# A change to a kernel

A Trainium2 kernel in raw Bass. Each change is traced through the code before it is run; then its result is given, and at the end why.

## The inputs

From the reference program:

~~~python
D_MODEL = 1024
BATCH = 1
SEQ = 256
DEPTH = 1
GDN_HEADS = 4
GDN_DK = 128
GDN_DV = 128
ML_HEADS = 4
ML_DK = 128
ML_DV = 128
CONV_WIDTH = 4
CHUNK = 64
GATE_SOFTCAP = 15.0
N_EXPERTS = 32
TOP_K = 4
D_EXPERT = 1024
SWIGLU_LIMIT = 7.0
SWIGLU_ALPHA = 1.702
EXPERT_BLOCK = 256
NORM_EPS = 1e-6
GDN_QK = GDN_HEADS * GDN_DK
GDN_V = GDN_HEADS * GDN_DV
ML_QK = ML_HEADS * ML_DK
ML_V = ML_HEADS * ML_DV
IN_WIDTHS = (GDN_QK, GDN_QK, GDN_V, GDN_V, GDN_HEADS, GDN_HEADS,
             ML_QK, ML_QK, ML_V, ML_V, ML_HEADS, ML_HEADS,
             D_MODEL, D_MODEL)
D_IN = sum(IN_WIDTHS)
SPLIT_POINTS = [int(s) for s in np.cumsum(IN_WIDTHS)[:-1]]
kernel_name = "hybrid_gdn_mlstm_moe_block"
~~~

The reference program's inputs, by name, type and shape:

~~~text
x: float32 [1, 256, 1024]
norm_mix: float32 [1, 1024]
w_in: float32 [1, 1024, 6160]
gdn_conv: float32 [1, 4, 1536]
gdn_a_log: float32 [1, 4]
gdn_dt_bias: float32 [1, 4]
gdn_norm: float32 [1, 128]
ml_conv: float32 [1, 4, 1024]
ml_b_i: float32 [1, 4]
ml_b_f: float32 [1, 4]
ml_norm: float32 [1, 512]
w_up_gdn: float32 [1, 512, 1024]
w_up_ml: float32 [1, 512, 1024]
w_out: float32 [1, 1024, 1024]
norm_ffn: float32 [1, 1024]
w_router: float32 [1, 1024, 32]
b_router: float32 [1, 32]
w_gate_up: float32 [1, 32, 1024, 2048]
b_gate_up: float32 [1, 32, 2048]
w_down: float32 [1, 32, 1024, 1024]
b_down: float32 [1, 32, 1024]
norm_final: float32 [1024]
~~~

## The kernel

This version passes the check below. Parts that the changes do not touch are left out, as marked.

~~~python
from contextlib import ExitStack
import concourse.bass as bass
from concourse import mybir
F32 = mybir.dt.float32
I32 = mybir.dt.int32
U32 = mybir.dt.uint32
ALU = mybir.AluOpType
ACT = mybir.ActivationFunctionType
AX = mybir.AxisListType
P = 128
GATE_SOFTCAP = 15.0
SWIGLU_LIMIT = 7.0
SWIGLU_ALPHA = 1.702
TOP_K = 4
NORM_EPS = 1e-6
# ... lines 16 to 21 stand in the diff
                  ml_b_i, ml_b_f, ml_norm, w_up_gdn, w_up_ml, w_out, norm_ffn, w_router,
                  b_router, w_gate_up, b_gate_up, w_down, b_down, norm_final, out):
    _, S, D = x.shape
    E = w_router.shape[2]
    FE = w_down.shape[2]
    H = gdn_a_log.shape[1]
    DH = gdn_norm.shape[1]
    T = S // P
    KC = D // P
# ... lines 31 to 37 stand in the diff
    c_ga = 4 * width
    c_gb = c_ga + H
    c_mq = c_gb + H
    c_mk, c_mv, c_mo = c_mq + width, c_mq + 2 * width, c_mq + 3 * width
    c_mi = c_mq + 4 * width
    c_gg = c_mi + 2 * H
    c_gm = c_gg + D
    PW = PIECE // KC
    in_cols = [c + PW * i for c, n in ((c_gq, 2), (c_gk, 2), (c_mq, 2), (c_mk, 2), (c_gv, 2), (c_mv, 2),
                                       (c_gz, 2), (c_mo, 2), (c_gg, 4), (c_gm, 4)) for i in range(n)]
    N_IN = len(in_cols)
    CONV_PIECES, NAT_FIRST, GATE_FIRST = 10, 10, 16
    UP_FIRST = N_IN
# ... lines 51 to 57 stand in the diff
        sems = {}
        def sem(name):
# ... lines 60 to 66 stand in the diff
        cvg = sb("cvg", [P, 3 * HC, S])
# ... lines 68 to 84 stand in the diff
        ub = lt[:, 2:4, :, :].rearrange("p h t i -> p (h t) i")
        st = ltm[:, 0:2, :, :].rearrange("p h t i -> p (h t) i")
        om = hn[:, 0, :].rearrange("p (t c) -> p t c", t=T)
        og = hn[:, 1, :].rearrange("p (t c) -> p t c", t=T)
        scr = cvm[:, 2 * HC - 2:2 * HC, :].rearrange("p a s -> p (a s)")
        ident = sb("ident", [P, P])
        triu = sb("triu", [P, P])
        striu = sb("striu", [P, P])
        ones = sb("ones", [P, P])
# ... lines 94 to 97 left out
        wsc = sb("wsc", [P, KC, 4 * H])
# ... lines 99 to 101 left out
        mnorm = sb("mnorm", [P, width])
        fnorm = sb("fnorm", [P, D])
        brt = sb("brt", [P, E])
        wr = sb("wr", [P, KC, E])
# ... lines 106 to 116 left out
        rows = sb("rows", [2 * H, S])
        arow = sb("arow", [H, S])
        cmrow = sb("cmrow", [H, S])
# ... lines 120 to 123 left out
        lg = sb("lg", [P, T, E])
# ... lines 125 to 127 left out
        g4 = sb("g4", [P, T, TOP_K])
        gsum = sb("gsum", [P, T])
        eiota = sb("eiota", [P, E])
        siota = sb("siota", [P, SLOTS])
# ... lines 132 to 144 stand in the diff
        B = [b[:, :] for b in bank] + [bank45[:, 0, :], bank45[:, 1, :], bank67[:, 0, :], bank67[:, 1, :]]
        onehot = decay[:, 0, :, :]
        weighted = decay[:, 1, :, :]
# ... lines 148 to 153 left out
        glu_u = cvm[:, 2:4, :].rearrange("p a s -> p (a s)")
        glu_s = cvm[:, 4:6, :].rearrange("p a s -> p (a s)")
        ysb = vb[:, :, :, :].rearrange("p h t i -> p (h t i)")
# ... lines 157 to 166 stand in the diff
        up_v = [w.rearrange("l (k p) c -> p (l k) c", p=P) for w in (w_up_ml, w_up_gdn)]
# ... lines 168 to 216 stand in the diff
        @block.gpsimd
        def _(pool):
            n = [0]
            def link(ins):
                n[0] += 1
                ins.then_inc(sem("pool_step"), 1)
                pool.wait_ge(sem("pool_step"), n[0])
            link(pool.memset(ident[:, :], 0.0))
            pool.affine_select(out=ident[:, :], in_=ident[:, :], compare_op=ALU.not_equal, fill=1.0, base=0,
                               pattern=[[-1, P]], channel_multiplier=1).then_inc(sem("ident_ready"), 1)
            link(pool.memset(ones[:, :], 1.0))
            pool.affine_select(out=triu[:, :], in_=ones[:, :], compare_op=ALU.is_ge, fill=0.0, base=0,
                               pattern=[[1, P]], channel_multiplier=-1).then_inc(sem("masks_ready"), 1)
            pool.affine_select(out=striu[:, :], in_=ones[:, :], compare_op=ALU.is_ge, fill=0.0, base=-1,
                               pattern=[[1, P]], channel_multiplier=-1).then_inc(sem("masks_ready"), 1)
            link(pool.memset(level[:, :, :], 0.0))
            for m, s in enumerate(LEVELS):
                v = level[:, m, :].rearrange("p (b h r) -> p b h r", h=2, r=s)[:, :, 1, :]
                link(pool.memset(v, -1.0))
                link(pool.affine_select(out=v, in_=v, compare_op=ALU.is_ge, fill=0.0, base=0,
                                        pattern=[[-2 * s, P // (2 * s)], [0, s]], channel_multiplier=1))
                pool.affine_select(out=v, in_=v, compare_op=ALU.is_ge, fill=0.0, base=s - 1,
                                   pattern=[[2 * s, P // (2 * s)], [0, s]],
                                   channel_multiplier=-1).then_inc(sem("levels_ready"), 1)
            pool.iota(eiota[:, :], [[1, E]], base=0, channel_multiplier=0,
                      allow_small_or_imprecise_dtypes=True).then_inc(sem("tables_ready"), 1)
# ... lines 243 to 254 stand in the diff
                dst = B[6 + j % 2]
                landed(pe, j)
                if 2 <= j <= CONV_PIECES + 1:
# ... lines 258 to 264 stand in the diff
                            lhs, rhs = hT[:, k, c * P:(c + 1) * P], w[:, k, :]
                        else:
                            lhs, rhs = w[:, k, c * P:(c + 1) * P], hT[:, k, :]
                        mm = pe.matmul(dst[:, c * S:(c + 1) * S], lhs, rhs, start=(k == 0), stop=(k == KC - 1))
                mm.then_inc(sem("piece_done"), 1)
            def transposes(src, banks, signal):
                for i, s in enumerate(src):
                    mm = pe.transpose(B[banks[i // 4]][:, (i % 4) * P:(i % 4 + 1) * P], s, ident[:, :])
                    if i % 4 == 3 or i == len(src) - 1:
# ... lines 274 to 289 left out
            pe.transpose(B[4][:, 0:96], prm[:, :], ident[0:96, 0:96]).then_inc(sem("prm_turned"), 1)
            for t in range(T):
                pe.wait_ge(sem("hn_ready"), t + 1)
                transposes([hn[:, t, k * P:(k + 1) * P] for k in range(KC)], [2 * t, 2 * t + 1], "h_turned")
            pe.wait_ge(sem("scal_loaded"), 32)
            pe.wait_ge(sem("hT_ready"), 2 * T)
            for t in range(T):
                for k in range(KC):
                    mm = pe.matmul(B[5][:, t * 4 * H:(t + 1) * 4 * H], hT[:, k, t * P:(t + 1) * P], wsc[:, k, :],
                                   start=(k == 0), stop=(k == KC - 1))
# ... lines 300 to 305 left out
            pe.matmul(B[5][:, 64 + 2 * H:64 + 4 * H], triu[:, :], g8[:, 1, :], start=True, stop=False,
                      skip_group_check=True)
            pe.matmul(B[5][:, 64 + 3 * H:64 + 4 * H], ones[:, :], g8[:, 0, H:2 * H], start=False, stop=True,
                      skip_group_check=True)
            pe.matmul(B[5][:, 96:96 + H], ones[:, :], g8[:, 0, 0:H], start=True, stop=True,
                      skip_group_check=True).then_inc(sem("cum_done"), 1)
            proj(2)
            pe.wait_ge(sem("row_source_ready"), 1)
            for t in range(T):
                pe.transpose(B[5][0:2 * H, 128 + t * P:128 + (t + 1) * P], rowsrc[:, t, :], ident[:, :])
            for t in range(T):
                mm = pe.transpose(B[4][0:H, 128 + t * P:128 + (t + 1) * P], acol[:, t, :], ident[:, :])
# ... lines 318 to 320 left out
            for i in range(HC):
                mm = pe.matmul(B[2 + i // 2][:, (i % 2) * S:(i % 2 + 1) * S], ones[:, :], attn[:, i, :, :],
# ... lines 323 to 325 left out
            for t in range(T):
                mm = pe.transpose(B[5][:, 480 + t * H:480 + (t + 1) * H], cmrow[:, t * P:(t + 1) * P], ident[0:H, 0:H])
            mm.then_inc(sem("runmax_turned"), 1)
            def spread(src, first, banks, signal):
                n = src.shape[0]
# ... lines 331 to 374 left out
            for h in range(H):
                pe.matmul(B[2 + h][:, 0:S], cvm[:, HC + h, 0:P], cvm[:, h, :], start=True, stop=True)
                pe.matmul(B[2 + h][:, S:S + P], cvm[:, HC + h, P:S], cvm[:, h, P:S], start=True,
# ... lines 378 to 383 left out
            pe.wait_ge(sem("conv_silu"), 3 * HC + 2 * HC)
            transposes([cvg[:, 2 * HC + h, t * P:(t + 1) * P] for h in range(H) for t in range(T)], (0, 1), "v_turned")
# ... lines 386 to 400 left out
            for t in range(T):
                for h in range(H):
                    for j in range(t + 1):
                        w = pt[:, h, t + j, :]
                        pe.matmul(B[2 + t][:, h * P:(h + 1) * P], w, mv_s[:, j, h * DH:(h + 1) * DH],
                                  start=(j == 0), stop=(j == t))
            for t in range(T):
                for h in range(H):
                    for j in range(t + 1):
                        mm = pe.matmul(B[4][:, t * H + h:t * H + h + 1], pt[:, h, t + j, :], ones[:, 0:1],
# ... lines 411 to 428 left out
            chunk_products(0, "u0_done", lambda h: (invT[:, h, 0, :], vb[:, h, 0, :]))
# ... lines 430 to 432 left out
            chunk_products(4, "o0_done", lambda h: (attn[:, h, 0, :], ua[:, h, :]))
            def lift(i):
                j = UP_FIRST + i
                landed(pe, j)
                if i == 0:
                    pe.wait_ge(sem("proj_taken"), N_IN - CONV_PIECES)
# ... lines 439 to 445 stand in the diff
                                       src[:, k, :], start=(k == 0), stop=(k == HC - 1))
                mm.then_inc(sem("piece_done"), 1)
            pe.wait_ge(sem("omT_ready"), 1)
# ... lines 449 to 454 left out
            chunk_products(0, "u1_done", lambda h: (invT[:, h, 1, :], ub[:, h, :]))
            pe.wait_ge(sem("u1_ready"), 1)
            pe.wait_ge(sem("omT_ready"), 1)
            chunk_products(2, "au_done", lambda h: (attn[:, h, 1, :], ua[:, h, :]))
            pe.wait_ge(sem("og_ready"), 1)
            transposes([og[:, t, h * P:(h + 1) * P] for h in range(H) for t in range(T)], (4, 5), "og_turned")
            pe.wait_ge(sem("ogT_ready"), 1)
            lift(2)
            lift(3)
            pe.wait_ge(sem("lift_taken"), 4)
# ... lines 465 to 471 stand in the diff
                            kk = 2 * i + k
                            mm = pe.matmul(B[2 * t + n], gate_g[:, kk, t * P:(t + 1) * P], w[:, k, n * HALF:(n + 1) * HALF],
                                           start=(kk == 0), stop=(kk == KC - 1))
                mm.then_inc(sem("piece_done"), 1)
            for t in range(T):
                pe.wait_ge(sem("h2_ready"), t + 1)
                transposes([hn[:, t, k * P:(k + 1) * P] for k in range(KC)], [4 + 2 * t, 5 + 2 * t], "h2_turned")
            pe.wait_ge(sem("h2T_ready"), 2 * T)
            pe.wait_ge(sem("tail_params"), 16 * 5)
            for k in range(KC):
                mm = pe.matmul(B[0][0:E, 0:S], wr[:, k, :], hT[:, k, :], start=(k == 0), stop=(k == KC - 1))
            mm.then_inc(sem("logitsT_done"), 1)
            pe.wait_ge(sem("logitsT_ready"), 1)
            for t in range(T):
                mm = pe.transpose(B[1][:, t * E:(t + 1) * E], eq_rows[:, t * P:(t + 1) * P], ident[0:E, 0:E])
            mm.then_inc(sem("logits_done"), 1)
# ... lines 488 to 497 stand in the diff
            mm.then_inc(sem("gates_turned"), 1)
            def gather(n):
                pe.wait_ge(sem("onehot_ready"), 2 * T * (n + 1) if isinstance(n, int) else n * (2 * T) + 2 * T)
                for b in range(2):
                    if isinstance(n, int):
# ... lines 503 to 505 left out
                    for k in range(KC // 2 * b, KC // 2 * (b + 1)):
# ... lines 507 to 510 left out
            def gate_up(n, e, local):
                pe.wait_ge(sem("xT_ready"), n * 2 + 2)
                pe.wait_ge(sem("picked_ready"), n * 2 + 2)
                if e == 0:
                    if not isinstance(n, int):
                        pe.wait_ge(sem("gu_taken"), n * 2)
                else:
                    pe.wait_ge(sem("gu_taken"), n * 2 + 1)
                for half in range(2):
                    for side in range(2):
                        at = side * FE + half * HALF
# ... lines 522 to 536 stand in the diff
                pe.wait_ge(sem("turned_copied"), n * 2)
                pe.wait_ge(sem("xT_ready"), n * 2)
                for i in range(0, 8, 2):
                    landed_in_pair(pe, n, local + i)
                    landed_in_pair(pe, n, local + i + 1)
                    for k in range(2):
                        block_ = i + k
                        col = (block_ % 4) * P + (block_ // 4) * SLOTS
# ... lines 545 to 551 stand in the diff
                                    mm.then_inc(sem("piece_done"), 1)
            def turn_act(n, e):
                pe.wait_ge(sem("act_ready"), n * 2 + (e + 1))
                for c in range(4):
                    mm = pe.transpose(B[6 + e][:, c * P:(c + 1) * P], act[:, e, c * P:(c + 1) * P], ident[:, :])
                mm.then_inc(sem("act_turned"), 1)
            def turn_weighted(n):
                pe.wait_ge(sem("weighted_ready"), n * (2 * T) + 2 * T)
                for t in range(T):
                    mm = pe.transpose(B[6][:, t * P:(t + 1) * P], weighted[:, t, :], ident[:, :])
                mm.then_inc(sem("weighted_turned"), 1)
            def scatter(n):
                pe.wait_ge(sem("y_copied"), n * 2)
                pe.wait_ge(sem("scat_ready"), n)
                for t in range(T):
                    for half in range(2):
                        mm = pe.matmul(B[2 * t + half], scat[:, t, :], ysb[:, half * HALF:(half + 1) * HALF],
# ... lines 569 to 585 stand in the diff
                pe.wait_ge(sem("onehot_ready"), n * (2 * T) + 4 * T)
                for b in (1, 0):
                    if b == 0:
                        pe.wait_ge(sem("turned_copied"), n * 2 + 1)
                    for k in range(KC // 2 * b, KC // 2 * (b + 1)):
# ... lines 591 to 593 left out
                    mm.then_inc(sem("gathered"), 1)
                pe.wait_ge(sem("xT_ready"), n * 2 + 3)
                turn_act(n, 1)
# ... lines 597 to 602 stand in the diff
                down(n, 8)
                gate_up(n, 1, 16)
# ... lines 605 to 608 left out
            pe.wait_ge(sem("scat_ready"), last)
            down(last, 0)
            pe.wait_ge(sem("y_copied"), last * 2)
            for t in range(T):
                for half in range(2):
                    mm = pe.matmul(B[2 * t + half], scat[:, t, :], ysb[:, half * HALF:(half + 1) * HALF],
                                   start=False, stop=True, skip_group_check=True)
            mm.then_inc(sem("sums_done"), 1)
        @block.vector
        def _(dve):
            steps = [0]
            def link(ins):
                steps[0] += 1
                ins.then_inc(sem("dve_step"), 1)
                dve.wait_ge(sem("dve_step"), steps[0])
            def signal(ins, name):
                ins.then_inc(sem(name), 1)
            def bc(ap, shape):
                return ap.to_broadcast(shape)
            dve.wait_ge(sem("x_squared"), T)
            link(dve.tensor_scalar(ss[:, 0:T], ss[:, 0:T], 1.0 / D, NORM_EPS, ALU.mult, ALU.add))
# ... lines 630 to 644 left out
            signal(dve.tensor_tensor(pre[:, :, :], B[5][:, 0:T * 4 * H].rearrange("p (t c) -> p t c", t=T),
                                     bc(sbias[:, :].unsqueeze(1), [P, T, 4 * H]), ALU.add), "pre_ready")
# ... lines 647 to 654 left out
            def conv(j):
                for c in range(2):
                    i = 2 * j + c
                    if i < 2 * HC:
                        dst, col, stride = cvg[:, i, :], i, 3 * HC
                    elif i < 4 * HC:
                        dst, col, stride = cvm[:, i - 2 * HC, :], 3 * HC * TAPS + i - 2 * HC, 2 * HC
                    else:
                        dst, col, stride = cvg[:, i - 2 * HC, :], i - 2 * HC, 3 * HC
                    src = B[6 + j % 2][:, c * S:(c + 1) * S]
# ... lines 665 to 723 left out
            for h in range(H):
                src = B[4 + h // 2][:, (h % 2) * S:(h % 2 + 1) * S]
# ... lines 726 to 832 left out
            dve.tensor_scalar(ss[:, :], ss[:, :], 1.0 / DH, NORM_EPS, ALU.mult, ALU.add).then_inc(sem("ml_ms_ready"), 1)
# ... lines 834 to 864 left out
            def merge_m(i):
                dve.wait_ge(sem("piece_done"), UP_FIRST + i + 1)
# ... lines 867 to 886 left out
            link(dve.tensor_tensor(og[:, 1, :], og[:, 1, :], B[2], ALU.add))
            for t in range(T):
                head_norm(og, scr, t, None, None, t * H)
            dve.tensor_scalar(ss[:, :], ss[:, :], 1.0 / DH, NORM_EPS, ALU.mult, ALU.add).then_inc(sem("gdn_ms_ready"), 1)
            dve.wait_ge(sem("gdn_root"), 1)
            link(dve.reciprocal(rstd[:, :], rstd[:, :]))
            for t in range(T):
                gated(og, t, bc(gnorm[:, :].unsqueeze(1), [P, H, DH]), z_s, "og_ready")
            for b in range(2):
                dve.wait_ge(sem("og_turned"), b + 1)
                ins = dve.tensor_copy(cvg[:, 2 * HC + 2 * b:2 * HC + 2 * b + 2, :].rearrange("p h i -> p (h i)"), B[4 + b])
# ... lines 898 to 901 left out
            for i in range(2):
                dve.wait_ge(sem("piece_done"), UP_FIRST + 2 + i + 1)
                for b in range(2):
                    at = slice(4 * i + 2 * b, 4 * i + 2 * b + 2)
                    v = gate_g[:, at, :].rearrange("p c s -> p (c s)")
                    link(dve.tensor_tensor(v, v, B[6 + b], ALU.mult))
                    ins = dve.tensor_tensor(v, v, gate_m[:, at, :].rearrange("p c s -> p (c s)"), ALU.add)
# ... lines 909 to 911 left out
            dve.wait_ge(sem("piece_done"), MOE_FIRST)
            for t in range(T):
                for n in range(2):
                    v = xs[:, t, n * HALF:(n + 1) * HALF]
                    ins = dve.tensor_tensor(v, v, B[2 * t + n], ALU.add)
# ... lines 917 to 920 left out
            dve.tensor_scalar(ss[:, 0:T], ss[:, 0:T], 1.0 / D, NORM_EPS, ALU.mult, ALU.add).then_inc(sem("ms2_ready"), 1)
# ... lines 922 to 932 left out
            dve.tensor_copy(eq_rows, B[0][0:E, 0:S]).then_inc(sem("logitsT_ready"), 1)
            dve.wait_ge(sem("logits_done"), 1)
            link(dve.tensor_tensor(lg[:, :, :], B[1][:, 0:T * E].rearrange("p (t e) -> p t e", t=T),
                                   bc(brt[:, :].unsqueeze(1), [P, T, E]), ALU.add))
            for t in range(T):
                link(dve.max(mx8[:, t, :], lg[:, t, :]))
                link(dve.max_index(ix8[:, t, :], mx8[:, t, :], lg[:, t, :]))
            link(dve.tensor_copy(ixf[:, :, :], ix8[:, :, :]))
            dve.tensor_tensor(g4[:, :, :], mx8[:, :, 0:TOP_K], bc(mx8[:, :, 0:1], [P, T, TOP_K]),
                              ALU.subtract).then_inc(sem("top_ready"), 1)
            dve.wait_ge(sem("tables_ready"), TABLES)
            for t in range(T):
# ... lines 945 to 951 stand in the diff
            link(dve.tensor_tensor(g4[:, :, :], g4[:, :, :], bc(gsum[:, :].unsqueeze(2), [P, T, TOP_K]), ALU.mult))
            for t in range(T):
                link(dve.tensor_tensor(eq[:, :, :], bc(eiota[:, :].unsqueeze(1), [P, TOP_K, E]),
# ... lines 955 to 978 stand in the diff
                        dve.tensor_scalar(onehot[:, t, e * SLOTS:(e + 1) * SLOTS], siota[:, :],
                                          posx[:, t, bass.ds(n * 2 + e, 1)], None,
                                          ALU.is_equal).then_inc(sem("onehot_ready"), 1)
            def make_weighted(n):
                for t in range(T):
                    for e in range(2):
                        dve.tensor_scalar(weighted[:, t, e * SLOTS:(e + 1) * SLOTS], siota[:, :],
                                          posx[:, t, bass.ds(n * 2 + e, 1)], gatex[:, t, bass.ds(n * 2 + e, 1)],
                                          ALU.is_equal, ALU.mult).then_inc(sem("weighted_ready"), 1)
            def make_picked(n):
                for e in range(2):
                    dve.tensor_copy(picked[:, e, :], bc(pick[:, bass.ds(n * 2 + e, 1)], [P, SLOTS])).then_inc(sem("picked_ready"), 1)
# ... lines 991 to 994 left out
            def glu(n, e, wait):
                wait()
                if not isinstance(n, int) or e:
# ... lines 998 to 1006 left out
                dve.scalar_tensor_tensor(out=glu_u, in0=glu_u, scalar=1.0, in1=glu_g, op0=ALU.add,
# ... lines 1008 to 1014 left out
            def pieces(n, local):
                return lambda: dve.wait_ge(sem("piece_done"), pieces_before(n, local))
# ... lines 1017 to 1031 stand in the diff
            take_scat(0)
            with dve.Fori(1, last) as n:
                dve.wait_ge(sem("gathered"), n * 2 + 2)
# ... lines 1035 to 1043 left out
            for t in range(T):
                for h in range(2):
                    v = xs[:, t, h * HALF:(h + 1) * HALF]
                    ins = dve.tensor_tensor(v, v, B[2 * t + h], ALU.add)
# ... lines 1048 to 1051 left out
            dve.tensor_scalar(ss[:, 0:T], ss[:, 0:T], 1.0 / D, NORM_EPS, ALU.mult, ALU.add).then_inc(sem("ms3_ready"), 1)
# ... lines 1053 to 1058 left out
        def _(se):
            rows_ = 0
            for src, name in ((gdn_conv, "l w (c p) -> (l w c) p"), (ml_conv, "l w (c p) -> (l w c) p"),
                              (norm_mix, "l (c p) -> (l c) p"), (norm_ffn, "l (c p) -> (l c) p")):
                v = src.rearrange(name, p=P)
                se.dma_start(prm[rows_:rows_ + v.shape[0], :], v).then_inc(sem("prm_loaded"), 16)
                rows_ += v.shape[0]
            se.dma_start(wsc[:, :, 0:2 * H], w_in_v[:, :, c_ga:c_ga + 2 * H]).then_inc(sem("scal_loaded"), 16)
            se.dma_start(wsc[:, :, 2 * H:4 * H], w_in_v[:, :, c_mi:c_mi + 2 * H]).then_inc(sem("scal_loaded"), 16)
            for at, src in ((sbias[:, 0:H], gdn_dt_bias), (sbias[:, 2 * H:3 * H], ml_b_i), (sbias[:, 3 * H:4 * H], ml_b_f),
                            (alog[:, :], gdn_a_log)):
                se.dma_start(at, src.rearrange("l c -> (l c)").partition_broadcast(P)).then_inc(sem("sbias_loaded"), 16)
# ... lines 1071 to 1076 left out
            se.dma_start(bgu[0:E, :], b_gate_up.rearrange("l e f -> (l e) f")).then_inc(sem("expert_bias"), 16)
# ... lines 1078 to 1092 left out
            def tap3(j):
                se.wait_ge(sem("piece_done"), j + 1)
                for c in range(2):
                    i = 2 * j + c
                    if i < 2 * HC:
                        dst, col, stride = cvg[:, i, :], i, 3 * HC
# ... lines 1099 to 1102 left out
                    at = col + (TAPS - 1) * stride
                    se.activation(dst, B[6 + j % 2][:, c * S:(c + 1) * S], ACT.Identity,
                                  scale=prmT[:, at:at + 1]).then_inc(sem("conv_tap3"), 1)
# ... lines 1106 to 1112 left out
            def square(first, n):
                se.wait_ge(sem("conv_silu"), first + HC)
# ... lines 1115 to 1136 left out
            square(HC, 2)
# ... lines 1138 to 1148 left out
            se.activation(pt[:, :, :, :].rearrange("p h b i -> p (h b i)"), pt[:, :, :, :].rearrange("p h b i -> p (h b i)"),
# ... lines 1150 to 1154 left out
            se.wait_ge(sem("conv_silu"), 4 * HC)
# ... lines 1156 to 1160 left out
            for j in range(CONV_PIECES, N_IN):
                se.wait_ge(sem("piece_done"), j + 1)
                if j < GATE_FIRST:
                    dst, func = ((mv_s, ACT.Identity), (z_s, ACT.Silu), (mo_s, ACT.Sigmoid))[(j - NAT_FIRST) // 2]
                    o = dst[:, :, (j % 2) * PW:(j % 2 + 1) * PW]
                    src = B[6 + j % 2].rearrange("p (t c) -> p t c", t=T)
                else:
                    i = j - GATE_FIRST
                    o = (gate_g if i < 4 else gate_m)[:, 2 * (i % 4):2 * (i % 4) + 2, :].rearrange("p c s -> p (c s)")
                    src, func = B[6 + j % 2], ACT.Sigmoid
                se.activation(o, src, func).then_inc(sem("proj_taken"), 1)
# ... lines 1172 to 1177 left out
            se.dma_start(bdn, b_down.rearrange("l e d -> (l e) d")).then_inc(sem("bdn_loaded"), 16)
# ... lines 1179 to 1183 left out
            def sigmoid(n, e):
                se.wait_ge(sem("glu_g_ready"), n * 2 + (e + 1))
                if isinstance(n, int):
                    if e:
                        se.wait_ge(sem("act_ready"), 1)
                else:
                    se.wait_ge(sem("act_ready"), n * 2 + e)
                se.activation(glu_s, glu_g, ACT.Sigmoid, scale=SWIGLU_ALPHA).then_inc(sem("glu_s_ready"), 1)
            def take_turned(n, e):
                se.wait_ge(sem("act_turned"), n * 2 + (e + 1))
                se.activation(actT[:, e, :], B[6 + e], ACT.Identity).then_inc(sem("turned_copied"), 1)
            def take_y(done):
# ... lines 1196 to 1207 stand in the diff
                sigmoid(n, 1)
                take_turned(n, 0)
                take_turned(n, 1)
            take_y(pieces_before(last, 8))
# ... lines 1212 to 1232 left out
~~~

## The check

Each version is built for the chip and then run in the instruction-level simulator with its race detector on. The run must end, and the outputs must be finite and agree with the reference within bounds. A version can fail by a data race, a semaphore race, a deadlock, NaN or inf, wrong values, a read of memory that it has not written, or a refusal by the build. The simulator fills memory that was never written with NaN and refuses most reads of bytes that still belong to an earlier tile.

## Change 1, to the kernel above

~~~diff
--- before.py
+++ after.py
@@ -16,6 +16,7 @@
 HALF = 512
 SLOTS = 64
 RING = 8
+EXPERT_RING = 12
 PIECE = 2048
 TAPS = 4
 def decoder_layer(nc, x, norm_mix, w_in, gdn_conv, gdn_a_log, gdn_dt_bias, gdn_norm, ml_conv,
@@ -31,7 +32,10 @@
     HC = H * DH // P
     assert DH == P and T == 2 and D == 1024 and FE == D and H == 4 and E == 32
     PAIRS = E // 2
-    ROUNDS = S // SLOTS
+    MORE = S // SLOTS - 1
+    EXTRA = 16
+    assert S * TOP_K // (SLOTS + 1) < EXTRA + 1 and EXTRA % 2 == 0
+    MOST_PAIRS = (E + EXTRA) // 2
     QS = float(DH) ** -0.5
     width = H * DH
     c_gq, c_gk, c_gv, c_gz = 0, width, 2 * width, 3 * width
@@ -51,7 +55,7 @@
     OUT_FIRST = UP_FIRST + 4
     MOE_FIRST = OUT_FIRST + 4
     PER_PAIR = 24
-    assert MOE_FIRST % RING == 0 and PER_PAIR % RING == 0
+    assert MOE_FIRST % RING == 0 and PER_PAIR % EXPERT_RING == 0
     with ExitStack() as ctx:
         def sb(name, shape, dt=F32):
             return ctx.enter_context(nc.sbuf_tensor(name, shape, dt))
@@ -60,7 +64,10 @@
             if name not in sems:
                 sems[name] = ctx.enter_context(nc.semaphore(name))
             return sems[name]
-        ring = sb("ring", [P, RING, PIECE])
+        ring = sb("ring", [P, EXPERT_RING, PIECE])
+        late = [ring[:, RING + i // 2, (i % 2) * T * width:(i % 2 + 1) * T * width] for i in range(8)]
+        rows4 = lambda v: v.rearrange("p (t c) -> p t c", t=T)
+        head4 = lambda v: v.rearrange("p (h t i) -> p h t i", h=H, t=T)
         xs = sb("xs", [P, T, D])
         hn = sb("hn", [P, T, D])
         hT = sb("hT", [P, KC, S])
@@ -68,17 +75,14 @@
         cvm = sb("cvm", [P, 2 * HC, S])
         gate_g = sb("gate_g", [P, KC, S])
         gate_m = sb("gate_m", [P, KC, S])
-        z_s = sb("z_s", [P, T, width])
-        mo_s = sb("mo_s", [P, T, width])
-        mv_s = sb("mv_s", [P, T, width])
+        z_s, mo_s, mv_s = rows4(late[0]), rows4(late[1]), rows4(late[2])
         decay = sb("decay", [P, H, T, P])
         pt = sb("pt", [P, H, 3, P])
-        lt = sb("lt", [P, H, T, P])
+        lt = head4(late[3])
         ltm = sb("ltm", [P, H, T, P])
-        inv = sb("inv", [P, H, T, P])
-        invT = sb("invT", [P, H, T, P])
-        t1 = sb("t1", [P, H, T, P])
-        attn = sb("attn", [P, H, T, P])
+        inv, invT = head4(late[4]), head4(late[5])
+        t1 = head4(late[6])
+        attn = head4(late[7])
         vb = sb("vb", [P, H, T, P])
         kd0 = sb("kd0", [P, H, P])
         ua = lt[:, 0:2, :, :].rearrange("p h t i -> p (h t) i")
@@ -132,13 +136,25 @@
         eq = sb("eq", [P, TOP_K, E])
         chosen = sb("chosen", [P, T, E])
         gates = sb("gates", [P, T, E])
-        gatesT = sb("gatesT", [E, S])
+        dead_pt = pt[:, :, :, :].rearrange("p h b i -> p (h b i)")
+        gatesT = dead_pt[0:E, 0:S]
         cnt = sb("cnt", [P, 4])
         n_pairs = sb("n_pairs", [P, 1], I32)
-        XCOLS = ROUNDS * E + 2
+        XCOLS = E + EXTRA + 2
         posx = sb("posx", [P, T, XCOLS])
         gatex = sb("gatex", [P, T, XCOLS])
         pick = sb("pick", [P, XCOLS])
+        ids = sb("ids", [1, XCOLS], I32)
+        ecol = sb("ecol", [P, 1])
+        rankT = dead_pt[0:E, S:2 * S]
+        again = sb("again", [E, MORE])
+        cntc = sb("cntc", [E, 1])
+        order = sb("order", [E, MORE])
+        totals = sb("totals", [P, MORE])
+        place = sb("place", [E, MORE, EXTRA])
+        placed = sb("placed", [E, EXTRA])
+        shift = sb("shift", [E, EXTRA])
+        half_n = sb("half_n", [P, EXTRA // 2])
         bank = [ctx.enter_context(nc.psum_tensor(f"bank{i}", [P, HALF], F32)) for i in range(4)]
         bank45 = ctx.enter_context(nc.psum_tensor("bank45", [P, 2, HALF], F32))
         bank67 = ctx.enter_context(nc.psum_tensor("bank67", [P, 2, HALF], F32))
@@ -157,10 +173,17 @@
         bdn = gate_m[0:E, KC // 2:KC, :].rearrange("p a s -> p (a s)")
         eq_rows = gate_m[0:E, 0, :]
         def landed(eng, j):
-            eng.wait_ge(sem(f"ring_full{j % RING if isinstance(j, int) else 0}"), 16 * (j // RING + 1))
+            eng.wait_ge(sem(f"ring_full{j % RING}"), 16 * (j // RING + 1))
+        BEFORE = MOE_FIRST // RING
+        def place_of(i):
+            return (RING + i) % EXPERT_RING
         def landed_in_pair(eng, n, local):
-            first = (MOE_FIRST + 2 * 8 - PER_PAIR) // RING
-            eng.wait_ge(sem(f"ring_full{local % RING}"), (n * (PER_PAIR // RING) + (first + local // RING + 1)) * 16)
+            i = local if isinstance(n, int) and n == 0 else local + 16 - PER_PAIR
+            s = place_of(i % EXPERT_RING)
+            eng.wait_ge(sem(f"ring_full{s}"),
+                        n * (PER_PAIR // EXPERT_RING * 16) + 16 * (i // EXPERT_RING + 1 + (BEFORE if s < RING else 0)))
+        def slot(n, local):
+            return place_of((local if isinstance(n, int) and n == 0 else local + 16 - PER_PAIR) % EXPERT_RING)
         def pieces_before(n, local):
             return n * PER_PAIR + (MOE_FIRST + 2 * 8 - PER_PAIR + local)
         w_in_v = w_in.rearrange("l (k p) c -> p (l k) c", p=P)
@@ -168,49 +191,58 @@
         out_v = w_out.rearrange("l (k p) c -> p (l k) c", p=P)
         gu_v = w_gate_up.rearrange("l e (k p) c -> (l e) p k c", p=P)
         dn_v = w_down.rearrange("l e (k p) c -> (l e) p k c", p=P)
-        def slot3(j, k):
-            return ring[:, j % RING, :].rearrange("p (k c) -> p k c", k=k)
+        def slot3(s, k):
+            return ring[:, s, :].rearrange("p (k c) -> p k c", k=k)
         block = ctx.enter_context(nc.Block())
         @block.sync
         def _(sp):
             sp.dma_start(xs[:, :, :], x.rearrange("b (t p) d -> p (b t) d", p=P)).then_inc(sem("x_loaded"), 16)
-            def put(j, local, src, k):
-                sp.dma_start(slot3(local, k), src).then_inc(sem(f"ring_full{local % RING}"), 16)
+            def put(s, src, k):
+                sp.dma_start(slot3(s, k), src).then_inc(sem(f"ring_full{s}"), 16)
             for j in range(MOE_FIRST):
                 if j >= RING:
                     sp.wait_ge(sem("piece_done"), j - RING + 1)
                 if j < N_IN:
-                    put(j, j, w_in_v[:, :, in_cols[j]:in_cols[j] + PW], KC)
+                    put(j % RING, w_in_v[:, :, in_cols[j]:in_cols[j] + PW], KC)
                 elif j < OUT_FIRST:
                     i = j - UP_FIRST
-                    put(j, j, up_v[i // 2][:, :, (i % 2) * HALF:(i % 2 + 1) * HALF], HC)
+                    put(j % RING, up_v[i // 2][:, :, (i % 2) * HALF:(i % 2 + 1) * HALF], HC)
                 else:
                     i = j - OUT_FIRST
-                    put(j, j, out_v[:, 2 * i:2 * i + 2, :], 2)
-            def gate_up(e, local, used):
+                    put(j % RING, out_v[:, 2 * i:2 * i + 2, :], 2)
+            def room(n, local):
+                if isinstance(n, int) and n == 0:
+                    if local < EXPERT_RING - RING:
+                        sp.wait_ge(sem("og_ready"), 1)
+                    else:
+                        sp.wait_ge(sem("piece_done"), MOE_FIRST - EXPERT_RING + local + 1)
+                else:
+                    sp.wait_ge(sem("piece_done"), pieces_before(n, local) - EXPERT_RING + 1)
+            def gate_up(n, e, local):
                 for k in range(KC):
-                    sp.wait_ge(sem("piece_done"), used(local + k))
-                    put(None, local + k, gu_v[bass.ds(e, 1), :, k, :].rearrange("e p c -> p e c"), 1)
-            def down(e0, local, used):
+                    room(n, local + k)
+                    put(slot(n, local + k), gu_v[bass.ds(e, 1), :, k, :].rearrange("e p c -> p e c"), 1)
+            def down(n, pair_of, local):
                 for i in range(8):
-                    sp.wait_ge(sem("piece_done"), used(local + i))
-                    put(None, local + i,
-                        dn_v[bass.ds(e0 + i % 2, 1), :, 2 * (i // 2):2 * (i // 2) + 2, :].rearrange("e p k c -> p (e k) c"), 2)
-            gate_up(0, 0, lambda l: MOE_FIRST + l - RING + 1)
-            gate_up(1, 8, lambda l: MOE_FIRST + l - RING + 1)
-            def pair(n, p, before):
-                used = lambda l: pieces_before(n, l) - RING + 1
-                gate_up(p * 2, 0, used)
-                down(before * 2, 8, used)
-                gate_up(p * 2 + 1, 16, used)
+                    room(n, local + i)
+                    put(slot(n, local + i),
+                        dn_v[bass.ds(pair_of[i % 2], 1), :, 2 * (i // 2):2 * (i // 2) + 2, :].rearrange("e p k c -> p (e k) c"), 2)
+            def item(i):
+                return sp.value_load(ids[0:1, bass.ds(i, 1)], min_val=0, max_val=E - 1)
+            gate_up(0, 0, 0)
+            gate_up(0, 1, 8)
             with sp.Fori(1, PAIRS) as n:
-                pair(n, n, n - 1)
-            sp.wait_ge(sem("n_pairs_ready"), 1)
-            last = sp.value_load(n_pairs[0:1, 0:1], min_val=PAIRS, max_val=PAIRS * ROUNDS)
+                gate_up(n, n * 2, 0)
+                down(n, (n * 2 - 2, n * 2 - 1), 8)
+                gate_up(n, n * 2 + 1, 16)
+            sp.wait_ge(sem("items_ready"), 1)
+            last = sp.value_load(n_pairs[0:1, 0:1], min_val=PAIRS, max_val=MOST_PAIRS)
             with sp.If(last > PAIRS):
                 with sp.Fori(PAIRS, last) as n:
-                    pair(n, n % PAIRS, (n - 1) % PAIRS)
-            down(2 * (PAIRS - 1), 0, lambda l: pieces_before(last, l) - RING + 1)
+                    gate_up(n, item(n * 2), 0)
+                    down(n, (item(n * 2 - 2), item(n * 2 - 1)), 8)
+                    gate_up(n, item(n * 2 + 1), 16)
+            down(last, (item(last * 2 - 2), item(last * 2 - 1)), 0)
             sp.wait_ge(sem("result_ready"), T)
             sp.dma_start(out.rearrange("b (t p) d -> p (b t) d", p=P), hn[:, :, :]).then_inc(sem("stored"), 16)
             sp.wait_ge(sem("stored"), 16)
@@ -243,12 +275,13 @@
             pool.iota(siota[:, :], [[1, SLOTS]], base=0, channel_multiplier=0,
                       allow_small_or_imprecise_dtypes=True).then_inc(sem("tables_ready"), 1)
             pool.wait_ge(sem("ident_ready"), 1)
-            for r in range(ROUNDS):
-                pool.tensor_copy(pick[:, r * E:(r + 1) * E], ident[:, 0:E]).then_inc(sem("tables_ready"), 1)
-            pool.memset(pick[:, ROUNDS * E:], 0.0).then_inc(sem("tables_ready"), 1)
+            pool.tensor_copy(pick[:, 0:E], ident[:, 0:E]).then_inc(sem("tables_ready"), 1)
+            pool.memset(pick[:, E:], 0.0).then_inc(sem("tables_ready"), 1)
+            pool.iota(ecol[:, :], [[1, 1]], base=0, channel_multiplier=1,
+                      allow_small_or_imprecise_dtypes=True).then_inc(sem("tables_ready"), 1)
             link(pool.memset(bgu[:, :], 0.0))
             pool.memset(prmT[:, 0:1], 0.0).then_inc(sem("bgu_zeroed"), 1)
-        TABLES = 2 + ROUNDS + 1
+        TABLES = 5
         @block.tensor
         def _(pe):
             def proj(j):
@@ -258,7 +291,7 @@
                     pe.wait_ge(sem("conv_done"), 2 * (j - 1))
                 if j >= CONV_PIECES + 2:
                     pe.wait_ge(sem("proj_taken"), j - 1 - CONV_PIECES)
-                w = slot3(j, KC)
+                w = slot3(j % RING, KC)
                 for c in range(2):
                     for k in range(KC):
                         if NAT_FIRST <= j < GATE_FIRST:
@@ -439,7 +472,7 @@
                 if i >= 1:
                     pe.wait_ge(sem("lift_taken"), i)
                 src = cvm[:, 0:HC, :] if i < 2 else cvg[:, 2 * HC:3 * HC, :]
-                w = slot3(j, HC)
+                w = slot3(j % RING, HC)
                 for c in range(4):
                     for k in range(HC):
                         mm = pe.matmul(B[6 + c // 2][:, (c % 2) * S:(c % 2 + 1) * S], w[:, k, c * P:(c + 1) * P],
@@ -465,7 +498,7 @@
             for i in range(4):
                 j = OUT_FIRST + i
                 landed(pe, j)
-                w = slot3(j, 2)
+                w = slot3(j % RING, 2)
                 for k in range(2):
                     for t in range(T):
                         for n in range(2):
@@ -488,10 +521,7 @@
             pe.wait_ge(sem("chosen_ready"), 1)
             pe.matmul(B[4][:, 0:E], striu[:, :], chosen[:, 0, :], start=True, stop=True)
             pe.matmul(B[4][:, E:2 * E], striu[:, :], chosen[:, 1, :], start=True, stop=False)
-            pe.matmul(B[4][:, E:2 * E], ones[:, :], chosen[:, 0, :], start=False, stop=True)
-            pe.matmul(B[4][:, 2 * E:3 * E], ones[:, :], chosen[:, 0, :], start=True, stop=False)
-            pe.matmul(B[4][:, 2 * E:3 * E], ones[:, :], chosen[:, 1, :], start=False,
-                      stop=True).then_inc(sem("ranks_done"), 1)
+            pe.matmul(B[4][:, E:2 * E], ones[:, :], chosen[:, 0, :], start=False, stop=True).then_inc(sem("ranks_done"), 1)
             pe.wait_ge(sem("gates_ready"), 1)
             for t in range(T):
                 mm = pe.transpose(B[5][0:E, t * P:(t + 1) * P], gates[:, t, :], ident[:, :])
@@ -522,15 +552,12 @@
                         pe.matmul(B[4 + half][side * SLOTS:(side + 1) * SLOTS, :], picked[:, e, :], bgu[:, at:at + HALF],
                                   start=True, stop=False, skip_group_check=True)
                 for k in range(KC):
-                    if isinstance(n, int):
-                        landed(pe, MOE_FIRST + local + k)
-                    else:
-                        landed_in_pair(pe, n, local + k)
+                    landed_in_pair(pe, n, local + k)
                     for half in range(2):
                         for side in range(2):
                             at = side * FE + half * HALF
                             mm = pe.matmul(B[4 + half][side * SLOTS:(side + 1) * SLOTS, :], xT[:, k, e * SLOTS:(e + 1) * SLOTS],
-                                           ring[:, (local + k) % RING, at:at + HALF], start=False, stop=(k == KC - 1),
+                                           ring[:, slot(n, local + k), at:at + HALF], start=False, stop=(k == KC - 1),
                                            skip_group_check=True)
                     mm.then_inc(sem("piece_done"), 1)
             def down(n, local):
@@ -545,7 +572,7 @@
                         for half in range(2):
                             for e in range(2):
                                 mm = pe.matmul(B[6 + half][e * SLOTS:(e + 1) * SLOTS, :], actT[:, e, col:col + SLOTS],
-                                               slot3(local + i + e, 2)[:, k, half * HALF:(half + 1) * HALF],
+                                               slot3(slot(n, local + i + e), 2)[:, k, half * HALF:(half + 1) * HALF],
                                                start=(i == 0 and k == 0), stop=(i == 6 and k == 1),
                                                skip_group_check=True)
                                 if k == 1 and half == 1:
@@ -569,17 +596,28 @@
                                        start=False, stop=False, skip_group_check=True)
                 mm.then_inc(sem("scattered"), 1)
             gather(0)
+            for t in range(T):
+                pe.transpose(B[1][0:E, t * P:(t + 1) * P], lg[:, t, :], ident[:, :])
+            for t in range(T):
+                mm = pe.matmul(B[0][0:E, 0:1], chosen[:, t, :], ones[:, 0:1], start=(t == 0), stop=(t == T - 1))
+            mm.then_inc(sem("counts_done"), 1)
+            pe.wait_ge(sem("expert_bias"), 16)
             pe.wait_ge(sem("gatesT_ready"), 1)
-            pe.wait_ge(sem("bdn_loaded"), 16)
-            for t in range(T):
-                for half in range(2):
-                    pe.matmul(B[2 * t + half], gatesT[:, t * P:(t + 1) * P], bdn[:, half * HALF:(half + 1) * HALF],
-                              start=True, stop=False, skip_group_check=True)
-            pe.wait_ge(sem("expert_bias"), 16)
-            pe.wait_ge(sem("n_pairs_ready"), 1)
-            last = pe.value_load(n_pairs[0:1, 0:1], min_val=PAIRS, max_val=PAIRS * ROUNDS)
             gate_up(0, 0, 0)
+            pe.wait_ge(sem("again_ready"), 1)
+            pe.matmul(B[0][0:E, 8:8 + MORE], striu[0:E, 0:E], again[:, :], start=True, stop=True)
+            pe.matmul(B[0][:, 16:16 + MORE], ones[0:E, :], again[:, :], start=True, stop=True).then_inc(sem("order_done"), 1)
             gate_up(0, 1, 8)
+            pe.wait_ge(sem("placed_ready"), 1)
+            for t in range(T):
+                pe.matmul(B[0][:, 32 + t * EXTRA:32 + (t + 1) * EXTRA], gatesT[:, t * P:(t + 1) * P], placed[:, :],
+                          start=True, stop=True)
+            for t in range(T):
+                pe.matmul(B[0][:, 64 + t * EXTRA:64 + (t + 1) * EXTRA], rankT[:, t * P:(t + 1) * P], placed[:, :],
+                          start=True, stop=False)
+                pe.matmul(B[0][:, 64 + t * EXTRA:64 + (t + 1) * EXTRA], ones[0:E, :], shift[:, :], start=False, stop=True)
+            pe.matmul(B[0][:, 96:96 + EXTRA], ecol[0:E, :].to_broadcast([E, P]), placed[:, :], start=True,
+                      stop=True).then_inc(sem("extra_done"), 1)
             turn_act(0, 0)
             pe.wait_ge(sem("turned_copied"), 1)
             def next_pair(n):
@@ -597,6 +635,13 @@
                 pe.wait_ge(sem("xT_ready"), n * 2 + 4)
                 turn_weighted(n)
             next_pair(0)
+            pe.wait_ge(sem("items_ready"), 1)
+            pe.wait_ge(sem("bdn_loaded"), 16)
+            for t in range(T):
+                for half in range(2):
+                    pe.matmul(B[2 * t + half], gatesT[:, t * P:(t + 1) * P], bdn[:, half * HALF:(half + 1) * HALF],
+                              start=True, stop=False, skip_group_check=True)
+            last = pe.value_load(n_pairs[0:1, 0:1], min_val=PAIRS, max_val=MOST_PAIRS)
             with pe.Fori(1, last) as n:
                 gate_up(n, 0, 0)
                 pe.wait_ge(sem("scat_ready"), n)
@@ -945,7 +990,7 @@
                 link(dve.tensor_tensor(eq[:, :, :], bc(eiota[:, :].unsqueeze(1), [P, TOP_K, E]),
                                        bc(ixf[:, t, 0:TOP_K].unsqueeze(2), [P, TOP_K, E]), ALU.is_equal))
                 link(dve.tensor_reduce(chosen[:, t, :], eq[:, :, :].rearrange("p j e -> p e j"), AX.X, ALU.add))
-            dve.memset(posx[:, :, ROUNDS * E:], -1.0).then_inc(sem("chosen_ready"), 1)
+            dve.memset(posx[:, :, E:], -1.0).then_inc(sem("chosen_ready"), 1)
             dve.wait_ge(sem("top_exp"), 1)
             link(dve.tensor_reduce(gsum[:, :], g4[:, :, :], AX.X, ALU.add))
             link(dve.reciprocal(gsum[:, :], gsum[:, :]))
@@ -955,24 +1000,14 @@
                                        bc(ixf[:, t, 0:TOP_K].unsqueeze(2), [P, TOP_K, E]), ALU.is_equal))
                 link(dve.tensor_tensor(eq[:, :, :], eq[:, :, :], bc(g4[:, t, :].unsqueeze(2), [P, TOP_K, E]), ALU.mult))
                 link(dve.tensor_reduce(gates[:, t, :], eq[:, :, :].rearrange("p j e -> p e j"), AX.X, ALU.add))
-            link(dve.memset(gatex[:, :, ROUNDS * E:], 0.0))
-            for r in range(ROUNDS):
-                ins = dve.tensor_copy(gatex[:, :, r * E:(r + 1) * E], gates[:, :, :])
-                if r < ROUNDS - 1:
-                    link(ins)
-            ins.then_inc(sem("gates_ready"), 1)
+            link(dve.memset(gatex[:, :, E:], 0.0))
+            dve.tensor_copy(gatex[:, :, 0:E], gates[:, :, :]).then_inc(sem("gates_ready"), 1)
             dve.wait_ge(sem("chosen_ready"), 1)
             dve.wait_ge(sem("ranks_done"), 1)
             link(dve.scalar_tensor_tensor(out=lg[:, :, :], in0=B[4][:, 0:T * E].rearrange("p (t e) -> p t e", t=T),
                                           scalar=1.0, in1=chosen[:, :, :], op0=ALU.add, op1=ALU.mult))
-            for r in range(ROUNDS):
-                link(dve.tensor_scalar(posx[:, :, r * E:(r + 1) * E], lg[:, :, :], -1.0 - r * SLOTS, None, ALU.add))
-            link(dve.tensor_reduce(cnt[:, 0:1], B[4][:, 2 * E:3 * E], AX.X, ALU.max))
-            for r in range(1, ROUNDS):
-                link(dve.tensor_scalar(cnt[:, r:r + 1], cnt[:, 0:1], float(r * SLOTS), None, ALU.is_gt))
-            link(dve.tensor_reduce(cnt[:, 0:1], cnt[:, 1:ROUNDS], AX.X, ALU.add))
-            dve.tensor_scalar(n_pairs[:, :], cnt[:, 0:1], float(PAIRS), float(PAIRS), ALU.mult,
-                              ALU.add).then_inc(sem("n_pairs_ready"), 1)
+            link(dve.tensor_scalar(posx[:, :, 0:E], lg[:, :, :], -1.0, None, ALU.add))
+            dve.wait_ge(sem("gates_ready"), 1)
             def make_onehot(n):
                 for t in range(T):
                     for e in range(2):
@@ -1017,15 +1052,51 @@
             make_onehot(0)
             make_weighted(0)
             make_picked(0)
+            dve.wait_ge(sem("gates_turned"), 1)
+            dve.tensor_copy(gatesT[:, :], B[5][0:E, 0:S]).then_inc(sem("gatesT_ready"), 1)
             take_xT(0, 0, 1)
             take_xT(0, 1, 2)
-            dve.wait_ge(sem("gates_turned"), 1)
-            dve.tensor_copy(gatesT[:, :], B[5][0:E, 0:S]).then_inc(sem("gatesT_ready"), 1)
-            dve.wait_ge(sem("n_pairs_ready"), 1)
-            last = dve.value_load(n_pairs[0:1, 0:1], min_val=PAIRS, max_val=PAIRS * ROUNDS)
+            dve.wait_ge(sem("counts_done"), 1)
+            link(dve.tensor_copy(rankT[:, :], B[1][0:E, 0:S]))
+            link(dve.tensor_copy(cntc[:, :], B[0][0:E, 0:1]))
+            for r in range(MORE):
+                ins = dve.tensor_scalar(again[:, r:r + 1], cntc[:, :], float((r + 1) * SLOTS), None, ALU.is_gt)
+                if r < MORE - 1:
+                    link(ins)
+            ins.then_inc(sem("again_ready"), 1)
             make_onehot(1)
             glu(0, 0, lambda: dve.wait_ge(sem("piece_done"), MOE_FIRST + 8))
+            dve.wait_ge(sem("order_done"), 1)
+            link(dve.tensor_copy(order[:, :], B[0][0:E, 8:8 + MORE]))
+            link(dve.tensor_copy(totals[:, :], B[0][:, 16:16 + MORE]))
+            for r in range(MORE):
+                for q in range(r):
+                    link(dve.tensor_tensor(order[:, r:r + 1], order[:, r:r + 1], totals[0:E, q:q + 1], ALU.add))
+            for r in range(MORE):
+                link(dve.tensor_scalar(place[:, r, :], eiota[0:E, 0:EXTRA], order[:, r:r + 1], again[:, r:r + 1],
+                                       ALU.is_equal, ALU.mult))
+            link(dve.tensor_reduce(placed[:, :], place[:, :, :].rearrange("p r k -> p k r"), AX.X, ALU.add))
+            link(dve.tensor_scalar(shift[:, :], place[:, 0, :], -float(SLOTS), None, ALU.mult))
+            for r in range(1, MORE):
+                ins = dve.scalar_tensor_tensor(out=shift[:, :], in0=place[:, r, :], scalar=-float((r + 1) * SLOTS),
+                                               in1=shift[:, :], op0=ALU.mult, op1=ALU.add)
+                if r < MORE - 1:
+                    link(ins)
+            ins.then_inc(sem("placed_ready"), 1)
+            link(dve.tensor_reduce(cnt[:, 0:1], totals[:, :], AX.X, ALU.add))
+            link(dve.tensor_scalar(half_n[:, :], eiota[:, 0:EXTRA // 2], 2.0, cnt[:, 0:1], ALU.mult, ALU.is_lt))
+            link(dve.tensor_reduce(cnt[:, 1:2], half_n[:, :], AX.X, ALU.add))
+            link(dve.tensor_scalar(n_pairs[:, :], cnt[:, 1:2], float(PAIRS), None, ALU.add))
             glu(0, 1, lambda: dve.wait_ge(sem("piece_done"), MOE_FIRST + 16))
+            dve.wait_ge(sem("extra_done"), 1)
+            x3 = lambda at: B[0][:, at:at + T * EXTRA].rearrange("p (t k) -> p t k", t=T)
+            link(dve.tensor_copy(gatex[:, :, E:E + EXTRA], x3(32)))
+            link(dve.tensor_scalar(posx[:, :, E:E + EXTRA], x3(64), -1.0, None, ALU.add))
+            link(dve.tensor_copy(pick[0:E, E:E + EXTRA], placed[:, :]))
+            link(dve.tensor_copy(ids[:, 0:E], eiota[0:1, :]))
+            dve.tensor_copy(ids[:, E:E + EXTRA], B[0][0:1, 96:96 + EXTRA]).then_inc(sem("items_ready"), 1)
+            dve.wait_ge(sem("items_ready"), 1)
+            last = dve.value_load(n_pairs[0:1, 0:1], min_val=PAIRS, max_val=MOST_PAIRS)
             make_picked(1)
             take_xT(1, 1, 3)
             take_xT(1, 0, 4)
@@ -1196,12 +1267,12 @@
                 se.wait_ge(sem("piece_done"), done)
                 for half in range(2):
                     se.activation(ysb[:, half * HALF:(half + 1) * HALF], B[6 + half], ACT.Identity).then_inc(sem("y_copied"), 1)
-            se.wait_ge(sem("n_pairs_ready"), 1)
-            last = se.value_load(n_pairs[0:1, 0:1], min_val=PAIRS, max_val=PAIRS * ROUNDS)
             sigmoid(0, 0)
+            sigmoid(0, 1)
             take_turned(0, 0)
-            sigmoid(0, 1)
             take_turned(0, 1)
+            se.wait_ge(sem("items_ready"), 1)
+            last = se.value_load(n_pairs[0:1, 0:1], min_val=PAIRS, max_val=MOST_PAIRS)
             with se.Fori(1, last) as n:
                 sigmoid(n, 0)
                 take_y(pieces_before(n, 16))
~~~

### Trace

1. Hunks in order.
 - Constants: `EXPERT_RING = 12`, `MORE = 3`, `EXTRA = 16`, `MOST_PAIRS = 24`.
 - `ring` grows to 12 slots. `z_s, mo_s, mv_s, lt, inv, invT, t1, attn` become views in slots 8 to 11.
 - `gatesT` and `rankT` become views of `pt`. `XCOLS` becomes 50. New small tables are added.
 - `landed`, `landed_in_pair`, `slot` and `room` are rewritten, and the SP stream with them; `ids` chooses experts after pair 15.
 - Pool: `tables_ready` reaches 5.
 - PE: counts, order and extra matmuls go into B[0], transposes of `lg` into B[1]; the `bdn` seed moves later.
 - DVE: builds `again`, `placed`, `shift`, `n_pairs` and `ids`.
 - ACT: `sigmoid(0, 1)` moves before `take_turned(0, 0)`.

2. Space. The ring adds 4 x 8192 = 32768 bytes. Eight tensors of 1024 fp32 values leave, 8 x 4096 = 32768. `gatesT` frees 1024, and `posx`, `gatex`, `pick` shrink from 130 columns to 50 (640 + 640 + 320 bytes). The new tables take well under 1 KiB. Space falls. Each late view has T*width = 1024 values, two per 2048-value slot, so shapes agree.

3. Ring arithmetic. N_IN = 24, OUT_FIRST = 28, MOE_FIRST = 32, BEFORE = 4. Slots 0 to 7 get four fills before the experts, slots 8 to 11 none. Pair 0, local 0: slot 8, wait 16. Local 4: slot 0, wait 16*(0+1+4) = 80, the fifth fill. Local 12: slot 8, wait 32. For n = 1, local 0: i = -8, -8 % 12 = 4, slot 0; wait is 32 + 16*(-1+1+4) = 96, the sixth fill. Real piece is 16, and 16 % 12 = 4, `place_of` 0: agrees. For n = 2, local 23: i = 15, slot 11, wait 64 + 32 = 96; piece 63 is the sixth fill of slot 11 (3, 15, 27, 39, 51, 63). `down(last, 0)` takes the same formula on both engines.

4. Slot reuse. Local 4 overwrites piece 24 and waits `piece_done` 32-12+5 = 25. Local 12 overwrites piece 32 and waits 33. For n = 1, local 0 is piece 48, waiting 37, which frees piece 36, slot 0. The general rule q-11 is right. No two DMAs to one slot are in flight together, since the older piece was consumed.

5. Do the first four expert loads, gated only by `og_ready` 1, overwrite live late data? `gated(og, t, ...)` runs twice, reading `z_s`. Does it signal after t = 0? Its body is left out; however PE waits `og_ready` 1 and then transposes `og` at both t, in unchanged passing code, so a signal at t = 0 would race there already. The signal is thus for both. `attn` and `ua` are last read by `au_done` products, `invT` and `ub` by `u1_done`; DVE needs those results before it forms `og`. `mo_s` and `mv_s` belong to the mLSTM output, whose `omT_ready` precedes. `t1` and `inv` feed `invT`. Later lifts read `cvg`. Closed by `og_ready`.

6. Can SP stall the lift pieces by waiting there? Pieces 0 to 31 are issued first, piece 31 needing `piece_done` 24. All that `og_ready` needs is already loaded. No cycle.

7. Is `pt` dead for `gatesT` and `rankT`? PE's score products ran before the merge. Whether another expert view in left-out lines 148 to 153 sits on `pt` cannot be seen.

8. B[0] and B[1]. `gather(0)` waits `onehot_ready` 4, incremented after DVE linked the `lg` and `posx` writes and copied the logits out. So `lg` is ready and both banks are free. The count chain writes B[0] column 0; DVE reads after `counts_done`. Order matmuls wait `again_ready`, which follows the linked reads of B[0] and B[1]. Extra matmuls wait `placed_ready`, after linked reads of columns 8 and 16. DVE reads columns 32, 64, 96 after `extra_done`. The seed matmuls wait `items_ready`, after those reads. Within B[0] each accumulation group finishes before the next start, so, as the Trainium skill's PSUM page states, clearing the bank's written bits harms no open group and leaves data.

9. B[4], B[5]. `gate_up(0, 0, 0)` writes B[5] after `gatesT_ready`. B[4] ranks were read before `onehot_ready`. The dropped column 2E:3E of ranks has no reader left.

10. Values. `striu` is 1 where column > row, so `order` counts lower experts in the same round; adding `totals` of earlier rounds gives a unique index. Experts with counts 64m+1 give m extras, and 16 extras need over 1024 choices, so at most 15. Extra position is rank+1 - 64(r+1) - 1, that is rank - 64(r+1). An unchosen token gives a negative number; an empty column gives -1. Neither matches `siota`. `half_n` counts k with 2k < cnt, hence ceil(cnt/2); 8 entries cover 15. `last` is at most 24, and the look-ahead reads columns 48 and 49, inside 50, set to -1, 0, 0.

11. Same-engine reads. `again` is used as a scalar after `order_done`, which follows `again_ready`. `order`, `totals`, `place`, `placed`, `shift`, `cnt` are linked. The last `ids` copy is followed by a wait on `items_ready`; `ids[:, 0:E]` and `n_pairs` are linked earlier. The VectorE page's warning on unsynchronised read-after-write is met by these waits.

12. Operands. `ecol[0:E]` broadcast is a step-0 stationary in fp32 with K = 32; `ones[0:E, :]` is fp32 with K = 32 too. All DVE inputs start at partition 0. `pick` is written by Pool under `tables_ready`: two iotas, copy, memset, ecol iota make 5 = `TABLES`. PE's `ecol` read follows through DVE's `placed_ready`. `item` reads `ids` on partition 0 after `items_ready`.

13. Deadlock in pair 0. ACT `sigmoid(0, 1)` needs `glu_g_ready` 2, which needs `gate_up(0, 1, 8)`; that needs `gu_taken` 1, `again_ready`, and ring pieces. DVE `glu(0, 0)` waits piece 40, then `order_done`, already issued by PE. PE then waits `placed_ready`, given before `glu(0, 1)`. PE waits `turned_copied` 1; ACT reaches it after `sigmoid(0, 1)`, needing only DVE. DVE's `extra_done` precedes `turn_act` on PE. `items_ready` follows; `next_pair(0)` gets `xT_ready` 3 and 4 afterwards. SP needs `items_ready` only after pair 15. Everything advances. Left-out lines 998 to 1006 of `glu` might name another wait, though the loop already runs the sigmoids before `take_turned`.

14. Weighing. No certain or possible fault was found on printed lines. The riskiest new access is the expert DMA into slots 8 to 11 over `z_s` and `attn`; `sp.wait_ge(sem("og_ready"), 1)` closes it. Residual risk is a hidden alias of `pt` and the register-indexed `value_load`. The forecast is a pass.

Verdict before the run: it passes the check (chance of passing: 77 in 100).

### Result

The version passed the check.

## Why change 1 passed

A near version failed with a data race:

~~~text
RaceCondition: Single-core race (core 0)
WRITE(ring) without proper synchronization with prior op WRITE(ring) that updates ring_full8 to 16, but this WRITE only waited on ring_full8 >= 0. Both are SDMA packets (numbered per (queue, engine) ring, over the whole run, in the order their producers registered them): prior is packets on HWDGE queue of SP (qSPDynamicHW) engines 0,1,2,3,4,5,6,7,8,9,10,11,12,13,14,15 (#33 on engine 0); current is packets on HWDGE queue of SP (qSPDynamicHW) engines 0,1,2,3,4,5,6,7,8,9,10,11,12,13,14,15 (#45 on engine 0): same ring (engine 0), but no packet from #33 up to (not including) #45 carries DMB or WB,  [cut]
[cut]
~~~

From that version to this one:

~~~diff
--- before.py
+++ after.py
@@ -212,5 +212,5 @@
                     put(j % RING, out_v[:, 2 * i:2 * i + 2, :], 2)
             def room(n, local):
-                if isinstance(n, int) and n == 0 and local < EXPERT_RING:
+                if isinstance(n, int) and n == 0:
                     if local < EXPERT_RING - RING:
                         sp.wait_ge(sem("og_ready"), 1)
@@ -603,4 +603,5 @@
             mm.then_inc(sem("counts_done"), 1)
             pe.wait_ge(sem("expert_bias"), 16)
+            pe.wait_ge(sem("gatesT_ready"), 1)
             gate_up(0, 0, 0)
             pe.wait_ge(sem("again_ready"), 1)
@@ -609,5 +610,4 @@
             gate_up(0, 1, 8)
             pe.wait_ge(sem("placed_ready"), 1)
-            pe.wait_ge(sem("gatesT_ready"), 1)
             for t in range(T):
                 pe.matmul(B[0][:, 32 + t * EXTRA:32 + (t + 1) * EXTRA], gatesT[:, t * P:(t + 1) * P], placed[:, :],
@@ -1053,8 +1053,8 @@
             make_weighted(0)
             make_picked(0)
+            dve.wait_ge(sem("gates_turned"), 1)
+            dve.tensor_copy(gatesT[:, :], B[5][0:E, 0:S]).then_inc(sem("gatesT_ready"), 1)
             take_xT(0, 0, 1)
             take_xT(0, 1, 2)
-            dve.wait_ge(sem("gates_turned"), 1)
-            dve.tensor_copy(gatesT[:, :], B[5][0:E, 0:S]).then_inc(sem("gatesT_ready"), 1)
             dve.wait_ge(sem("counts_done"), 1)
             link(dve.tensor_copy(rankT[:, :], B[1][0:E, 0:S]))
~~~

The easiest place to break is the first reuse of slots 8 to 11. Pair 0 fills slot 8 with piece 32 at local 0, and local 12 refills it with piece 44. In `room`, every local of 4 or more in pair 0 now takes `MOE_FIRST - EXPERT_RING + local + 1`, which is 33 at local 12, so PE has consumed piece 32. PE consumes it only after its `ring_full8` wait of 16.

The near version sent local 12 to the general branch. `pieces_before(0, 12)` is 36 there, so the wait was 25: pair 0 has only 16 pieces, and the formula runs 8 low. The message fits: the prior write brings `ring_full8` to 16, and the later one had seen only 0. Packet #33 is piece 32 and #45 is piece 44, counting the `xs` load as #0. The message supplies the rule: two writes to one slot need an ordering, and sharing a ring gives none. The Trainium skill's DMA page agrees.

The other hunks order B[5]. `gate_up(0, 0, 0)` writes it, and the near version waited `gatesT_ready` only after both gate-ups, so DVE's copy of B[5] into `gatesT` was likely exposed. That hazard alone was not run. Now the wait precedes the first gate-up, and the copy precedes `take_xT`.

The trace in hindsight. The forecast was right. Step 4 decided it: 25 for local 4, 33 for local 12 and 37 for piece 48 all recount. Step 3's waits of 80, 96 and 96 recount too. Step 9 names the wait that protects B[5]. Step 14 ranked the load over `z_s` and `attn` as the riskiest access, while the near version broke at the refill that step 4 had closed. Step 5 rested on the left-out body of `gated`, step 7 on unseen aliases of `pt`, and step 13 on left-out `glu` lines; the pass settles these doubts for the simulated run. It settles nothing about the chip.

To carry over. When a ring grows and its first round has fewer pieces than the steady formula assumes, compute the producer's wait at the first refill of each new slot, and compare it with the piece that slot holds. Where a bank's reader is moved, check that the next writer waits for that read.
